# A change to a kernel

A Trainium2 kernel in Tile for eight cores. Each change is traced through the code before it is run; then its result is given, and at the end why.

## The inputs

From the reference program:

~~~python
D_MODEL = 1024
BATCH = 1
SEQ = 2048
DEPTH = 1
CHUNK = 64
N_META = 16
D_MIX = 2 * D_MODEL
SB_WIDTH = D_MIX // 2
SB_HEAD_DIM = 64
SB_HEADS = SB_WIDTH // SB_HEAD_DIM
SB_QBLOCK = 128
SSD_WIDTH = D_MIX - SB_WIDTH
SSD_HEAD_DIM = 64
SSD_HEADS = SSD_WIDTH // SSD_HEAD_DIM
SSD_GROUPS = 2
SSD_HEADS_PER_GROUP = SSD_HEADS // SSD_GROUPS
SSD_STATE = 128
SSD_CONV = 4
SSD_XBC = SSD_WIDTH + 2 * SSD_GROUPS * SSD_STATE
IN_WIDTHS = (SB_WIDTH, SB_WIDTH, SB_WIDTH, SB_WIDTH, SSD_WIDTH, SSD_XBC, SSD_HEADS)
D_IN = sum(IN_WIDTHS)
EPS = 1e-5
DT_MIN = 1e-3
DT_MAX = 1e-1
kernel_name = "hybrid_stickbreak_ssd_block"
_drawn_inputs = setup_float32
def setup_float32(seed: int = 0) -> dict:
    key = jax.random.key(0)
    ks = jax.random.split(key, 13)
    nrm = jax.random.normal
    x = nrm(ks[0], (BATCH, SEQ, D_MODEL), jnp.float32)
    meta_tokens = nrm(ks[1], (N_META, D_MODEL), jnp.float32)
    norm_w = 1.0 + 0.02 * nrm(ks[2], (DEPTH, D_MODEL), jnp.float32)
    w_in = nrm(ks[3], (DEPTH, D_MODEL, D_IN), jnp.float32) * D_MODEL ** -0.5
    conv_w = nrm(ks[4], (DEPTH, SSD_CONV, SSD_XBC), jnp.float32) * SSD_CONV ** -0.5
    conv_b = 0.02 * nrm(ks[5], (DEPTH, SSD_XBC), jnp.float32)
    dt0 = jnp.exp(jax.random.uniform(ks[6], (DEPTH, SSD_HEADS), jnp.float32,
                                     minval=math.log(DT_MIN), maxval=math.log(DT_MAX)))
    dt_bias = dt0 + jnp.log(-jnp.expm1(-dt0))
    a_log = jnp.log(jax.random.uniform(ks[7], (DEPTH, SSD_HEADS), jnp.float32, minval=1.0, maxval=16.0))
    d_skip = 1.0 + 0.1 * nrm(ks[8], (DEPTH, SSD_HEADS), jnp.float32)
    sb_norm_w = 1.0 + 0.02 * nrm(ks[9], (DEPTH, SB_WIDTH), jnp.float32)
    ssd_norm_w = 1.0 + 0.02 * nrm(ks[10], (DEPTH, SSD_WIDTH), jnp.float32)
    w_out = nrm(ks[11], (DEPTH, D_MIX, D_MODEL), jnp.float32) * D_MIX ** -0.5
    final_norm_w = 1.0 + 0.02 * nrm(ks[12], (D_MODEL,), jnp.float32)
    return {"x": x, "meta_tokens": meta_tokens, "norm_w": norm_w, "w_in": w_in,
            "conv_w": conv_w, "conv_b": conv_b, "dt_bias": dt_bias, "a_log": a_log,
            "d_skip": d_skip, "sb_norm_w": sb_norm_w, "ssd_norm_w": ssd_norm_w,
            "w_out": w_out, "final_norm_w": final_norm_w}
def setup_float32(seed=0):
    import zlib
    import numpy as np
    out = dict(_drawn_inputs(seed))
    spreads = {}
    factors = {'meta_tokens': 2.964,
     'conv_b': 3.799,
     'sb_norm_w': 5.717,
     'ssd_norm_w': 5.745,
     'final_norm_w': 2.892}
    for name, (base, spread) in spreads.items():
        noise = np.random.default_rng([zlib.crc32(name.encode()), seed]).standard_normal(out[name].shape)
        drawn = base * np.exp(spread * noise) if base else spread * noise
        out[name] = jnp.asarray(drawn.astype(out[name].dtype))
    for name, factor in factors.items():
        out[name] = (out[name] * factor).astype(out[name].dtype)
    return out
def setup_inputs():
    return {k: jnp.asarray(v).astype(jnp.bfloat16) for k, v in setup_float32(0).items()}
~~~

## The kernel

This version passes the check below.

~~~python
from concourse import bass, mybir
E = mybir.EngineType
F = mybir.ActivationFunctionType
A = mybir.AluOpType
BF = mybir.dt.bfloat16
F32 = mybir.dt.float32
GROUPS = [list(range(8))]
EPS = 1e-5
CLAMP = float(2 ** 31)
def input_shard_spec():
    return {}
def kernel(tc, ins, outs):
    nc = tc.nc
    out = outs[0]
    x, meta = ins["x"], ins["meta_tokens"]
    w_in, w_out = ins["w_in"], ins["w_out"]
    pid = nc.partition_id()
    def mm(o, l, r, start, stop=True):
        nc.tensor.matmul(o, l, r, start=start, stop=stop, skip_group_check=True)
    with (
        tc.sbuf_pool(name="cst", bufs=1) as cst,
        tc.sbuf_pool(name="xp", bufs=1) as xp,
        tc.sbuf_pool(name="wk", bufs=2) as wk,
        tc.psum_pool(name="pz", bufs=3) as pz,
        tc.psum_pool(name="pf", bufs=2) as pf,
        tc.psum_pool(name="px", bufs=2) as px,
        tc.psum_pool(name="po", bufs=1) as po,
    ):
        from contextlib import ExitStack
        region = ExitStack()
        region.enter_context(tc.manual_schedule(engines={E.PE, E.Activation, E.DVE, E.Pool, E.SP}))
        def zbank():
            return pz.tile([128, 512], F32, name="z", tag="z")
        def bank(dt=F32, n=512):
            return pf.tile([128, n], dt, name="f", tag="f")
        turn = [0]
        def anyb():
            turn[0] += 1
            return zbank() if turn[0] % 5 < 3 else bank()
        defer = []
        wup = px.tile([128, 512], F32, name="wup", tag="X")
        U0, W0, C0 = 0, 36864, 36864 + 32768
        D0 = C0 + 16384
        E0 = D0 + 14720
        grp = pid // 4
        wv_in = w_in[0, :, :].rearrange("(k p) c -> p k c", p=128)
        mt = cst.tile([16, 1024], BF, name="mt")
        xres = cst.tile([128, 2, 1024], BF, name="xres")
        xt = [xp.tile([128, 1024], BF, name=f"xt{i}", offset=W0 + 2048 * i) for i in range(8)]
        nwb = cst.tile([128, 8], BF, name="nwb")
        nc.scalar.dma_start(out=mt[:], in_=meta[:, :])
        nc.scalar.dma_start(out=nwb[:], in_=ins["norm_w"][0, :].rearrange("(k p) -> p k", p=128))
        def wload(t, o, off, w):
            nc.sync.dma_start(out=t[:, :, o:o + w], in_=wv_in[:, :, bass.ds(off, w)])
        wk_t = cst.tile([128, 8, 128], BF, name="wk_t")
        wq_t = cst.tile([128, 8, 128], BF, name="wq_t")
        wv_t = cst.tile([128, 8, 128], BF, name="wv_t")
        wx_t = xp.tile([128, 8, 384], BF, name="wx_t", offset=E0)
        wg_t = xp.tile([128, 8, 258], BF, name="wg_t", offset=E0 + 6144)
        nc.sync.dma_start(out=xres[:, 1, :], in_=x[0, bass.ds(pid * 128 + 1024, 128), :])
        def xload(i):
            nc.sync.dma_start(out=xt[i][:], in_=x[0, 128 * i:128 * i + 128, :])
        for i in range(4):
            xload(i)
        wload(wk_t, 0, 1024 + pid * 128, 128)
        xload(4)
        xload(5)
        wload(wq_t, 0, pid * 128, 128)
        xload(6)
        xload(7)
        wload(wv_t, 0, 2048 + pid * 128, 128)
        wload(wx_t, 0, 5120 + pid * 128, 128)
        wload(wg_t, 0, 3072 + pid * 128, 128)
        wload(wg_t, 128, 4096 + pid * 128, 128)
        wload(wg_t, 256, 6656 + pid * 2, 2)
        cwb = cst.tile([128, 3, 4], BF, name="cwb")
        cbb = cst.tile([128, 3], BF, name="cbb")
        for i, off in enumerate([pid * 128, 1024 + grp * 128, 1280 + grp * 128]):
            nc.sync.dma_start(out=cwb[:, i, :], in_=ins["conv_w"][0, :, bass.ds(off, 128)].rearrange("a p -> p a"))
            nc.sync.dma_start(out=cbb[:, i:i + 1], in_=ins["conv_b"][0, bass.ds(off, 128)].unsqueeze(1))
        wload(wx_t, 128, 6144 + grp * 128, 128)
        wload(wx_t, 256, 6400 + grp * 128, 128)
        hv = cst.tile([128, 3, 2], BF, name="hv")
        for i, nm in enumerate(["dt_bias", "a_log", "d_skip"]):
            nc.sync.dma_start(out=hv[:, i, :], in_=ins[nm][0, bass.ds(pid * 2, 2)].partition_broadcast(128))
        nc.sync.dma_start(out=xres[:, 0, :], in_=x[0, bass.ds(pid * 128, 128), :])
        def const(name, val, sel=None, dt=BF, fill=0.0, n=128):
            t = cst.tile([128, n], dt, name=name)
            nc.gpsimd.memset(t[:], val)
            if sel is not None:
                op, base, cm, step = sel
                nc.gpsimd.affine_select(out=t[:], in_=t[:], compare_op=op, fill=fill, base=base,
                                        pattern=[[step, n]], channel_multiplier=cm)
            return t
        ident = const("ident", 1.0, (A.is_equal, 0, 1, -1))
        uT = xp.tile([128, 8, 2304], BF, name="uT", offset=U0)
        nc.gpsimd.memset(uT[:, :, 2064:2304], 0.0)
        zero = cst.tile([128, 512], BF, name="zero")
        nc.vector.memset(zero[:], 0.0)
        trA = const("trA", 1.0, (A.is_ge, 0, 1, -1))
        ntrA = const("ntrA", -1.0, (A.is_ge, 0, 1, -1))
        coA = const("coA", 1.0, (A.is_gt, 0, -1, 1))
        trS = const("trS", 1.0, (A.is_ge, 0, -1, 1))
        ones = const("ones", 1.0)
        negm = const("negm", 0.0, (A.is_ge, 0, -1, 1), fill=-1e30)
        kT = cst.tile([128, 2304], BF, name="kT")
        nc.gpsimd.memset(kT[:, 2064:2304], 0.0)
        qT = cst.tile([128, 2048], BF, name="qT")
        V = cst.tile([128, 9, 2, 128], BF, name="V")
        xr = xp.tile([128, 2067], BF, name="xr", offset=D0)
        nc.gpsimd.memset(xr[:, 0:3], 0.0)
        br = xp.tile([128, 2, 516], BF, name="br", offset=D0 + 4160)
        b0r = cst.tile([128, 19], BF, name="b0r")
        nc.gpsimd.memset(b0r[:, 0:3], 0.0)
        gz = cst.tile([128, 16, 256], BF, name="gz")
        dtr = cst.tile([128, 17, 2], F32, name="dtr")
        nc.gpsimd.memset(dtr[:], 0.0)
        wm = [cst.tile([128, 2, 128], BF, name=f"wm{h}") for h in range(2)]
        for h in range(2):
            nc.gpsimd.memset(wm[h][:], 0.0)
        cw = cst.tile([128, 3, 4], F32, name="cw")
        cb = cst.tile([128, 3], F32, name="cb")
        hvf = cst.tile([128, 3, 2], F32, name="hvf")
        cdg = cst.tile([128, 3, 4, 128], BF, name="cdg")
        sX = cst.tile([128, 2064], BF, name="sX")
        sB0 = cst.tile([128, 16], BF, name="sB0")
        sBo = cst.tile([128, 2, 512], BF, name="sBo")
        sBC = cst.tile([128, 4, 2, 512], BF, name="sBC")
        epst = cst.tile([128, 1], F32, name="epst")
        nc.vector.memset(epst[:], EPS)
        anchor = []
        def act(*a, **k):
            i_ = nc.scalar.activation(*a, **k)
            for p_ in anchor:
                tc.add_manual_dep(i_.ins, p_.ins.name,
                                  mybir.DependencyInfo(mybir.DependencyClass.NoSync, mybir.DependencyReason.DATA),
                                  reason="act tables")
            return i_
        def new_phase(table):
            return nc.scalar.preload_act_table_set(table)
        LE, SI = "natural_log_exp_and_others", "silu_and_others"
        new_phase(LE)
        def rstd_of(ssq, n, name, parts=128):
            l = wk.tile([128, n], F32, name=name + "l", tag="rsl%d" % n)
            r = wk.tile([128, n], F32, name=name + "r", tag="rsr%d" % n)
            act(l[:parts], ssq[:parts], F.Ln, scale=1.0 / 1024, bias=epst[:parts, 0:1])
            act(r[:parts], l[:parts], F.Exp, scale=-0.5)
            return r
        def sumsq(dst, src, eng, parts=128):
            if eng == 0:
                j = xp.tile([128, 1024], BF, name="junkA", offset=D0 + 10560)
                act(j[:parts], src, F.Square, accum_out=dst)
            else:
                j = xp.tile([128, 1024], BF, name="junkV", offset=D0 + 8448)
                nc.vector.scalar_tensor_tensor(j[:parts], src, 1.0, src, op0=A.mult, op1=A.mult, accum_out=dst)
        def scale_w(t, o, n):
            nc.gpsimd.tensor_tensor(t[:, :, o:o + n], t[:, :, o:o + n], nwb[:].unsqueeze(2).to_broadcast([128, 8, n]), op=A.mult)
        def copy(dst, src, eng):
            if eng == 0:
                act(dst, src, F.Copy)
            else:
                nc.vector.tensor_copy(dst, src)
        def collective(dst, src, **kw):
            with tc.collective(replica_groups=GROUPS, shared_outs=[dst], sems=1) as cc:
                (recv,) = cc.sems
                cc.remote_dma_broadcast_einops(dst, src, remote_sem=recv, **kw)
                cc.wait_inc(recv, 16, acquire=[dst])
        uo = xp.tile([128, 8, 128], BF, name="uo", offset=C0)
        srcs = {"own": (xres[:, 1, :], 128), "meta": (mt[:], 16)}
        for i in range(8):
            srcs[i] = (xt[i][:], 128)
        def norm_group(names):
            sq = wk.tile([128, 2], F32, name="sqg", bufs=3)
            for n_, nm in enumerate(names):
                src, parts = srcs[nm]
                if parts < 128:
                    nc.vector.memset(sq[:, n_:n_ + 1], 1.0)
                sumsq(sq[:parts, n_:n_ + 1], src, n_, parts)
            return sq
        def diags(names, r):
            out_ = []
            for n_, nm in enumerate(names):
                parts = srcs[nm][1]
                dg = wk.tile([128, 128], BF, name="dg", bufs=4)
                nc.vector.tensor_scalar(dg[:parts, :parts], ident[:parts, :parts], r[:parts, n_:n_ + 1], None, op0=A.mult)
                out_.append(dg)
            return out_
        def transp_group(names, dgs):
            ev = []
            for n_, nm in enumerate(names):
                src, parts = srcs[nm]
                dg = dgs[n_]
                for hf in range(2):
                    p = anyb()
                    for k in range(4):
                        kk = 4 * hf + k
                        mm(p[:, 128 * k:128 * k + parts], src[:, 128 * kk:128 * kk + 128], dg[:parts, :parts], True)
                    pv = p[:].rearrange("p (k t) -> p k t", k=4)[:, :, 0:parts]
                    if nm == "own":
                        dst = uo[:, 4 * hf:4 * hf + 4, :]
                    else:
                        t0 = 0 if nm == "meta" else 16 + 128 * nm
                        dst = uT[:, 4 * hf:4 * hf + 4, t0:t0 + parts]
                    ev.append((dst, pv, hf))
            return ev
        def later_(f):
            if defer_on[0]:
                defer.append(f)
            else:
                f()
        defer_on = [False]
        def getb():
            return bank() if defer_on[0] else anyb()
        def projT(dst, w, t0, n, eng):
            p = getb()
            for k in range(8):
                mm(p[:, :n], w[:, k, :], uT[:, k, t0:t0 + n], k == 0, k == 7)
            later_(lambda: copy(dst, p[:, :n], eng))
        def proj_v(j0, nj, eng):
            p = getb()
            for j in range(nj):
                for e in range(2):
                    o = 256 * j + 128 * e
                    b = 256 * (j0 + j) + e
                    for k in range(8):
                        mm(p[:, o:o + 128], uT[:, k, b:b + 255:2], wv_t[:, k, :], k == 0, k == 7)
            later_(lambda: copy(V[:, j0:j0 + nj, :, :], p[:, :256 * nj].rearrange("p (j e c) -> p j e c", j=nj, e=2), eng))
        def proj_k(c, eng):
            projT(kT[:, 16 + 512 * c:528 + 512 * c], wk_t, 16 + 512 * c, 512, eng)
        def proj_q(c, eng):
            projT(qT[:, 512 * c:512 * c + 512], wq_t, 16 + 512 * c, 512, eng)
        def proj_x(c, eng):
            t0 = 16 + 512 * c
            projT(xr[:, 3 + t0:515 + t0], wx_t[:, :, 0:128], t0, 512, eng)
        def conv(dst, src, i, t0, n):
            p = getb()
            for j in range(4):
                mm(p[:, :n], cdg[:, i, j, :], src[:, t0 + j:t0 + j + n], j == 0, j == 3)
            act(dst, p[:, :n], F.Silu, bias=cb[:, i:i + 1])
        def proj_g(i):
            p = getb()
            for k in range(8):
                mm(p[:, :258], uT[:, k, 16 + 128 * i:144 + 128 * i], wg_t[:, k, :], k == 0, k == 7)
            act(gz[:, i, :], p[:, :256], F.Silu)
            nc.vector.tensor_copy(dtr[:, i + 1, :], p[:, 256:258])
        G = [["own", "meta"], [0, 1], [2, 3], [4, 5], [6, 7]]
        for _ in range(16):
            mm(wup[:], zero[:, :128], zero[:], True)
        dgs = diags(G[0], rstd_of(norm_group(G[0]), 2, "rg"))
        for g_ in range(5):
            sn = norm_group(G[g_ + 1]) if g_ < 4 else None
            ev = transp_group(G[g_], dgs)
            if g_ < 4:
                dgs = diags(G[g_ + 1], rstd_of(sn, 2, "rg"))
            for e_ in ev:
                copy(*e_)
            if g_ == 0:
                collective(uT[:, :, 1040:2064], uo[:], repeat="R p k t -> S p k (R t)")
                scale_w(wk_t, 0, 128)
                scale_w(wq_t, 0, 128)
                scale_w(wv_t, 0, 128)
                scale_w(wx_t, 0, 128)
            if g_ == 2:
                projT(kT[:, 0:16], wk_t, 0, 16, 1)
                proj_k(0, 1)
            if g_ == 3:
                proj_q(0, 0)
                proj_v(0, 2, 1)
        nc.gpsimd.tensor_copy(cw[:], cwb[:])
        nc.gpsimd.tensor_copy(cb[:], cbb[:])
        nc.gpsimd.tensor_copy(hvf[:], hv[:])
        for i in range(3):
            for j in range(4):
                nc.gpsimd.tensor_scalar(cdg[:, i, j, :], ident[:], cw[:, i, j:j + 1], None, op0=A.mult)
        new_phase(SI)
        proj_k(1, 1)
        proj_q(1, 0)
        proj_v(2, 2, 1)
        projT(xr[:, 3:19], wx_t[:, :, 0:128], 0, 16, 1)
        proj_x(0, 0)
        scale_w(wg_t, 0, 258)
        proj_x(1, 1)
        scale_w(wx_t, 128, 256)
        p = bank()
        for k in range(8):
            mm(p[:16, :2], uT[:, k, 0:16], wg_t[:, k, 256:258], k == 0, k == 7)
        nc.vector.tensor_copy(dtr[:16, 0, :], p[:16, :2])
        proj_g(0)
        proj_g(1)
        conv(sX[:, 0:16], xr, 0, 0, 16)
        for c in range(2):
            conv(sX[:, 16 + 512 * c:528 + 512 * c], xr, 0, 16 + 512 * c, 512)
        for i in range(2, 8):
            proj_g(i)
        new_phase(LE)
        wo = xp.tile([128, 16, 1024], BF, name="wo", offset=W0)
        nc.sync.dma_start(out=wo[:], in_=w_out[0, :, :].rearrange("(k p) c -> p k c", p=128))
        snw_b = cst.tile([128, 16], BF, name="snw_b")
        snw = cst.tile([128, 16], F32, name="snw")
        nc.sync.dma_start(out=snw_b[:, 0:8], in_=ins["sb_norm_w"][0, :].rearrange("(k p) -> p k", p=128))
        nc.sync.dma_start(out=snw_b[:, 8:16], in_=ins["ssd_norm_w"][0, :].rearrange("(k p) -> p k", p=128))
        fw = cst.tile([128, 1024], BF, name="fw")
        nc.sync.dma_start(out=fw[:], in_=ins["final_norm_w"][:].partition_broadcast(128))
        ysend = [xp.tile([128, 8, 256], BF, name=f"ysend{i}", offset=E0 + 4096 * i) for i in range(2)]
        ubc = xp.tile([128, 8, 515], BF, name="ubc", offset=D0 + 6272)
        units = [(c, j, h) for c in range(4) for j in range(2 * c + 1, -1, -1) for h in range(2)]
        NU = len(units)
        ust = [dict() for _ in units]
        chunk = [dict(X=[None, None], O=None) for _ in range(4)]
        def st_a(u):
            c, j, h = units[u]
            hp = slice(64 * h, 64 * h + 64)
            last = j == 2 * c + 1
            e3 = wk.tile([128, 3, 528], BF, name="e3", bufs=6)
            ust[u]["e3"] = e3
            q0 = 512 * c
            for e in range(2):
                z = zbank()
                b = 256 * j + e
                if last:
                    mm(z[:, 0:272], kT[hp, b:b + 255:2], qT[hp, q0 + 240:q0 + 512], True)
                    b = 256 * j + 256 + e
                    mm(z[:, 272:288], kT[hp, b:b + 255:2], qT[hp, q0 + 496:q0 + 512], True)
                    act(e3[:, 1 - e, 240:528], z[:, 0:288], F.Exp, scale=0.125)
                else:
                    mm(z[:], kT[hp, b:b + 255:2], qT[hp, q0:q0 + 512], True)
                    act(e3[:, 1 - e, 0:512], z[:], F.Exp, scale=0.125)
        def st_sel(u):
            c, j, h = units[u]
            e3 = ust[u]["e3"]
            def sel(c0, c1, base):
                nc.gpsimd.affine_select(out=e3[:, 0:2, c0:c1], in_=e3[:, 0:2, c0:c1], compare_op=A.is_gt,
                                        fill=0.0, base=base - 1, pattern=[[1, 2], [1, c1 - c0]],
                                        channel_multiplier=-2)
            if j == 2 * c + 1:
                nc.gpsimd.memset(e3[:, 1:3, 128:240], 0.0)
                sel(240, 496, 0)
                sel(512, 528, 0)
            elif j == 2 * c:
                sel(0, 240, 16)
        def rng(u):
            c, j, h = units[u]
            return (240, 528) if j == 2 * c + 1 else (0, 512)
        def st_b(u):
            e3 = ust[u]["e3"]
            lo, hi = rng(u)
            nc.vector.tensor_scalar(e3[:, 0:2, lo:hi], e3[:, 0:2, lo:hi], CLAMP, None, op0=A.min)
            nc.vector.scalar_tensor_tensor(e3[:, 2, lo:hi], e3[:, 1, lo:hi], 1.0, e3[:, 0, lo:hi],
                                           op0=A.add, op1=A.mult)
            lg = wk.tile([128, 528], BF, name="lg", bufs=5)
            ust[u]["lg"] = lg
            nc.gpsimd.tensor_tensor(lg[:, lo:hi], e3[:, 1, lo:hi], e3[:, 2, lo:hi], op=A.add)
        def st_ln(u):
            lo, hi = rng(u)
            lg = ust[u]["lg"]
            act(lg[:, lo:hi], lg[:, lo:hi], F.Ln, bias=1.0)
        def st_tr(u):
            c, j, h = units[u]
            lg = ust[u]["lg"]
            if j == 2 * c + 1:
                X = px.tile([128, 512], F32, name="X", tag="X")
                chunk[c]["X"][h] = X
                mm(X[:], zero[:, :128], zero[:], True)
                mm(X[:, 240:512], trA[:], lg[:, 240:512], False)
                mm(X[:, 0:16], trA[:], lg[:, 512:528], False)
                mm(X[:, 496:512], ones[:], lg[:, 512:528], False)
            else:
                X = chunk[c]["X"][h]
                mm(X[:], trA[:], lg[:, 0:512], False)
        def st_q(u):
            c, j, h = units[u]
            X = chunk[c]["X"][h]
            Q = wk.tile([128, 528], BF, name="Q", bufs=3)
            ust[u]["Q"] = Q
            if j == 2 * c + 1:
                act(Q[:, 240:512], X[:, 240:512], F.Exp, scale=-1.0)
                act(Q[:, 512:528], X[:, 0:16], F.Exp, scale=-1.0)
            else:
                act(Q[:, 0:512], X[:], F.Exp, scale=-1.0)
        def st_co(u):
            c, j, h = units[u]
            X, lg = chunk[c]["X"][h], ust[u]["lg"]
            if j == 2 * c + 1:
                mm(X[:, 0:16], ntrA[:], lg[:, 512:528], False)
                mm(X[:, 240:512], coA[:], lg[:, 240:512], False)
            elif j > 0:
                mm(X[:], coA[:], lg[:, 0:512], False)
        def st_w(u):
            c, j, h = units[u]
            e3, Q = ust[u]["e3"], ust[u]["Q"]
            lo = rng(u)[0]
            nc.vector.tensor_tensor(e3[:, 1:3, lo:512], e3[:, 1:3, lo:512],
                                    Q[:, lo:512].unsqueeze(1).to_broadcast([128, 2, 512 - lo]), op=A.mult)
            if lo:
                nc.vector.tensor_tensor(wm[h][:, :, 112:128], e3[:, 1:3, 512:528],
                                        Q[:, 512:528].unsqueeze(1).to_broadcast([128, 2, 16]), op=A.mult)
        def st_av(u):
            c, j, h = units[u]
            e3 = ust[u]["e3"]
            last = j == 2 * c + 1
            if last and h == 0:
                O = po.tile([128, 512], F32, name="O", tag="O")
                chunk[c]["O"] = O
                mm(O[:], zero[:, :128], zero[:], True)
            O = chunk[c]["O"]
            o = 256 * h
            for e in range(2):
                if last:
                    mm(O[:, o + 192:o + 256], wm[h][:, e, :], V[:, j + 1, e, 64 * h:64 * h + 64], False)
                for i in range(1 if last else 0, 4):
                    mm(O[:, o + 64 * i:o + 64 * i + 64], e3[:, 1 + e, 128 * i:128 * i + 128],
                       V[:, j, e, 64 * h:64 * h + 64], False)
            if j == 0:
                s0 = 4 * (c % 2)
                nc.vector.tensor_tensor(ysend[c // 2][:, s0:s0 + 4, 64 * h:64 * h + 64],
                                        O[:, o:o + 256].rearrange("p (i d) -> p i d", d=64),
                                        gz[:, 4 * c:4 * c + 4, 64 * h:64 * h + 64], op=A.mult)
        def tick(T, fill):
            def ok(i):
                return 0 <= i < NU
            if ok(T - 5):
                st_co(T - 5)
            if ok(T - 3):
                st_tr(T - 3)
            if ok(T - 4):
                st_q(T - 4)
            if ok(T):
                st_a(T)
            if ok(T - 5):
                st_w(T - 5)
            if ok(T - 1):
                st_b(T - 1)
            if ok(T):
                st_sel(T)
            if ok(T - 2):
                st_ln(T - 2)
            now = list(defer)
            defer.clear()
            for f in now:
                f()
            for f in fill:
                f()
            if ok(T - 5):
                st_av(T - 5)
        def flush():
            for f in defer:
                f()
            defer.clear()
        ddg = cst.tile([128, 128], BF, name="ddg")
        dcol = cst.tile([128, 1], F32, name="dcol")
        nc.gpsimd.tensor_copy(dcol[0:64], hvf[0:64, 2, 0:1])
        nc.gpsimd.tensor_copy(dcol[64:128], hvf[64:128, 2, 1:2])
        nc.gpsimd.tensor_scalar(ddg[:], ident[:], dcol[:, 0:1], None, op0=A.mult)
        def sm(name, dt=F32):
            return cst.tile([128, 17, 2], dt, name=name)
        def hb(i):
            return hvf[:, i, :].unsqueeze(1).to_broadcast([128, 17, 2])
        ssd = {}
        def ssd_prelim():
            av = cst.tile([128, 2], F32, name="av")
            act(av[:], hvf[:, 1, :], F.Exp)
            nc.vector.tensor_scalar(av[:], av[:], -1.0, None, op0=A.mult)
            dv, dn, dt_ = sm("dv"), sm("dn"), sm("dt_")
            nc.vector.tensor_tensor(dv[:], dtr[:], hb(0), op=A.add)
            nc.vector.scalar_tensor_tensor(dn[:], dv[:], -1.0, dv[:], op0=A.mult, op1=A.min)
            act(dn[:], dn[:], F.Exp)
            act(dn[:], dn[:], F.Ln, bias=1.0)
            nc.vector.scalar_tensor_tensor(dt_[:], dv[:], 0.0, dn[:], op0=A.max, op1=A.add)
            nc.gpsimd.affine_select(out=dt_[:, 0, :], in_=dt_[:, 0, :], compare_op=A.is_gt, fill=0.0, base=16,
                                    pattern=[[0, 2]], channel_multiplier=-1)
            dA, ndA = sm("dA", BF), sm("ndA", BF)
            nc.vector.tensor_tensor(dA[:], dt_[:], av[:].unsqueeze(1).to_broadcast([128, 17, 2]), op=A.mult)
            nc.vector.tensor_scalar(ndA[:], dA[:], -1.0, None, op0=A.mult)
            yield
            p = bank()
            mm(p[:, 0:34], trS[:], dA[:].rearrange("p a b -> p (a b)"), True)
            mm(p[:, 64:98], ones[:], dA[:].rearrange("p a b -> p (a b)"), True)
            yield
            ac, eA, dE, cD = sm("ac"), sm("eA"), sm("dE"), sm("cD")
            nc.vector.tensor_copy(ac[:].rearrange("p a b -> p (a b)"), p[:, 0:34])
            nc.vector.tensor_tensor(dE[:].rearrange("p a b -> p (a b)"), p[:, 64:98], ac[:].rearrange("p a b -> p (a b)"), op=A.subtract)
            act(dE[:], dE[:], F.Exp)
            act(cD[:].rearrange("p a b -> p (a b)"), p[:, 64:98], F.Exp)
            act(eA[:], ac[:], F.Exp)
            ssd.update(dt_=dt_, dA=dA, ndA=ndA, eA=eA, dE=dE, cD=cD)
        hst = cst.tile([128, 128], F32, name="hst")
        def bc64(t, n0, n, parts=128):
            return t[:parts, n0:n0 + n, :].unsqueeze(3).to_broadcast([parts, n, 2, 64])
        def r4(ap, n):
            return ap.rearrange("p (n h d) -> p n h d", n=n, h=2)
        def ssd_meta():
            dt_, dE = ssd["dt_"], ssd["dE"]
            p = bank(BF, 1024)
            nc.tensor.transpose(p[:16, 0:128], sX[:, 0:16], ident[:])
            nc.tensor.transpose(p[:16, 256:384], sB0[:], ident[:])
            xd0 = wk.tile([16, 128], BF, name="xd0")
            b0 = wk.tile([16, 128], BF, name="b0")
            nc.vector.tensor_tensor(r4(xd0[:], 1), r4(p[:16, 0:128], 1), bc64(dt_, 0, 1, 16), op=A.mult)
            nc.vector.tensor_tensor(r4(xd0[:], 1), r4(xd0[:], 1), bc64(dE, 0, 1, 16), op=A.mult)
            nc.vector.tensor_copy(b0[:], p[:16, 256:384])
            p = bank()
            mm(p[:, 0:128], b0[:], xd0[:], True)
            nc.vector.tensor_copy(hst[:], p[:, 0:128])
            hcur = wk.tile([128, 128], BF, name="hb", bufs=3)
            ssd["h"] = hcur
            nc.vector.tensor_copy(hcur[:], hst[:])
        def Bt(n, i=0):
            c, o = (n - 1) // 4, 128 * ((n - 1) % 4)
            return sBC[:, c, i, o:o + 128]
        def ssd_pair(n):
            dt_, dA, ndA, eA, dE, cD = (ssd[k] for k in ("dt_", "dA", "ndA", "eA", "dE", "cD"))
            t0 = 16 + 128 * (n - 1)
            p = bank(BF, 1024)
            for a in range(2):
                ta = t0 + 128 * a
                nc.tensor.transpose(p[:, 128 * a:128 * a + 128], sX[:, ta:ta + 128], ident[:])
                nc.tensor.transpose(p[:, 256 + 128 * a:384 + 128 * a], Bt(n + a), ident[:])
            yield
            xd = wk.tile([128, 256], BF, name="xd")
            xe = wk.tile([128, 256], BF, name="xe")
            bn = wk.tile([128, 256], BF, name="bn")
            nc.vector.tensor_tensor(r4(xd[:], 2), r4(p[:, 0:256], 2), bc64(dt_, n, 2), op=A.mult)
            act(bn[:], p[:, 256:512], F.Copy)
            nc.gpsimd.tensor_tensor(r4(xe[:], 2), r4(xd[:], 2), bc64(dE, n, 2), op=A.mult)
            sg = bank()
            mm(sg[:], ident[:], negm[:].unsqueeze(1).to_broadcast([128, 4, 128]), True)
            mm(sg[:], trS[:], ndA[:, n:n + 2, :].rearrange("p a b -> p (a b)").unsqueeze(2).to_broadcast([128, 4, 128]), False)
            for a in range(2):
                for h in range(2):
                    o = 256 * a + 128 * h
                    mm(sg[:, o:o + 128], dA[:, n + a, h:h + 1].to_broadcast([128, 128]), trS[:], False)
            yield
            L = wk.tile([128, 512], BF, name="L")
            act(L[:], sg[:], F.Exp)
            cbp = bank()
            for a in range(2):
                mm(cbp[:, 128 * a:128 * a + 128], Bt(n + a), Bt(n + a, 1), True)
            for a in range(2):
                mm(cbp[:, 256 + 128 * a:384 + 128 * a], bn[:, 128 * a:128 * a + 128], xe[:, 128 * a:128 * a + 128], True)
            yield
            def hstep(a):
                for h in range(2):
                    nc.vector.scalar_tensor_tensor(hst[:, 64 * h:64 * h + 64], hst[:, 64 * h:64 * h + 64],
                                                   cD[:, n + a, h:h + 1],
                                                   cbp[:, 256 + 128 * a + 64 * h:320 + 128 * a + 64 * h], op0=A.mult, op1=A.add)
                hcur = wk.tile([128, 128], BF, name="hb", bufs=3)
                nc.vector.tensor_copy(hcur[:], hst[:])
                return hcur
            h0 = ssd["h"]
            h1 = hstep(0)
            M = wk.tile([128, 512], BF, name="M")
            nc.vector.tensor_tensor(M[:].rearrange("p (a h t) -> p a h t", a=2, h=2),
                                    L[:].rearrange("p (a h t) -> p a h t", a=2, h=2),
                                    cbp[:, 0:256].rearrange("p (a t) -> p a t", a=2).unsqueeze(2).to_broadcast([128, 2, 2, 128]),
                                    op=A.mult)
            ssd["h"] = hstep(1)
            y = bank()
            mm(y[:], zero[:, :128], zero[:], True)
            for a in range(2):
                ta = t0 + 128 * a
                mm(y[:, 128 * a:128 * a + 128], sX[:, ta:ta + 128], ddg[:], False)
            mm(y[:, 256:384], Bt(n, 1), h0[:], False)
            yield
            mm(y[:, 384:512], Bt(n + 1, 1), h1[:], False)
            for a in range(2):
                for h in range(2):
                    o = 128 * a + 64 * h
                    mm(y[:, o:o + 64], M[:, 256 * a + 128 * h:256 * a + 128 * h + 128], xd[:, o:o + 64], False)
            yield
            y1 = wk.tile([128, 256], F32, name="y1", bufs=1)
            nc.vector.tensor_tensor(r4(y1[:], 2), r4(y[:, 256:512], 2), bc64(eA, n, 2), op=A.mult)
            y2 = wk.tile([128, 256], BF, name="y2")
            nc.vector.tensor_tensor(y2[:], y1[:], y[:, 0:256], op=A.add)
            i = n - 1
            nc.gpsimd.tensor_tensor(ysend[i // 8][:, i % 8:i % 8 + 2, 128:256], y2[:].rearrange("p (a d) -> p a d", a=2),
                                    gz[:, i:i + 2, 128:256], op=A.mult)
        yrec = [xp.tile([128, 8, 256], BF, name=f"yrec{i}", offset=C0 + 4096 * i) for i in range(2)]
        fin = [xp.tile([128, 1024], BF, name=f"fin{i}", offset=C0 + 8192 + 2048 * i) for i in range(2)]
        gat = [xp.tile([128, 8, 1024], BF, name=f"gat{i}", offset=U0 + 16384 * i) for i in range(2)]
        def exchange(dst, src, **kw):
            with tc.collective(replica_groups=GROUPS, shared_outs=[dst[:]], sems=1) as cc:
                (recv,) = cc.sems
                inc = cc.remote_dma_broadcast_einops(dst[:], src[:], remote_sem=recv, **kw)
                cc.wait_inc(recv, 16, acquire=[dst[:]])
        def final(hf):
            exchange(yrec[hf], ysend[hf], rearrange="R p S c -> S p R c")
            yield
            yr = yrec[hf]
            sq = wk.tile([128, 2], F32, name="sqf")
            j0 = xp.tile([128, 8, 128], BF, name="junkA", offset=D0 + 10560)
            act(j0[:], yr[:, :, 0:128], F.Square, accum_out=sq[:, 0:1])
            j1 = xp.tile([128, 8, 128], BF, name="junkV", offset=D0 + 8448)
            nc.vector.scalar_tensor_tensor(j1[:], yr[:, :, 128:256], 1.0, yr[:, :, 128:256], op0=A.mult, op1=A.mult,
                                           accum_out=sq[:, 1:2])
            r = rstd_of(sq, 2, "rf")
            yT = xp.tile([128, 2, 8, 128], BF, name="yT", offset=D0)
            yield
            for s in range(2):
                yn = xp.tile([128, 8, 128], BF, name="yn", offset=D0 + 12672)
                nc.vector.tensor_scalar(yn[:], yr[:, :, 128 * s:128 * s + 128], r[:, s:s + 1], None, op0=A.mult)
                p = bank(BF, 1024)
                for R in range(8):
                    nc.tensor.transpose(p[:, 128 * R:128 * R + 128], yn[:, R, :], ident[:])
                copy(yT[:, s, :, :], p[:].rearrange("p (a b) -> p a b", a=8), s)
                yield
            hr = xp.tile([128, 1024], F32, name="hr", offset=D0 + 4096)
            for n in range(2):
                p = bank()
                for k in range(16):
                    mm(p[:], yT[:, k // 8, k % 8, :], wo[:, k, 512 * n:512 * n + 512], k == 0, k == 15)
                    if k == 7:
                        yield
                nc.vector.tensor_tensor(hr[:, 512 * n:512 * n + 512], p[:], xres[:, hf, 512 * n:512 * n + 512], op=A.add)
                yield
            sq = wk.tile([128, 1], F32, name="sqh")
            sumsq(sq[:, 0:1], hr[:], 0)
            r = rstd_of(sq, 1, "rh")
            nc.vector.scalar_tensor_tensor(fin[hf][:], hr[:], r[:, 0:1], fw[:], op0=A.mult, op1=A.mult)
            yield
            exchange(gat[hf], fin[hf], repeat="R p f -> S p R f")
            nc.sync.dma_start(out=out[0, 1024 * hf:1024 * hf + 1024, :].rearrange("(r p) d -> p r d", p=128), in_=gat[hf][:])
        def bc_load():
            nc.sync.dma_start(out=ubc[:], in_=uT[:, :, bass.ds((pid % 4) * 512 + 13, 515)])
            projT(b0r[:, 3:19], wx_t[:, :, 128:256], 0, 16, 1)
        def bc_proj(i, t0, n):
            p = bank()
            for k in range(8):
                mm(p[:, :n], wx_t[:, k, 128 + 128 * i:256 + 128 * i], ubc[:, k, t0:t0 + n], k == 0, k == 7)
            later_(lambda: copy(br[:, i, t0:t0 + n], p[:, :n], 1))
        early = [
            lambda: proj_k(2, 1), lambda: proj_v(4, 2, 1), lambda: (proj_q(2, 0), bc_load()),
            lambda: proj_x(2, 1), lambda: proj_x(3, 1),
            lambda: (bc_proj(0, 0, 258), bc_proj(0, 258, 257)), lambda: (bc_proj(1, 0, 258), bc_proj(1, 258, 257)),
            lambda: proj_k(3, 1), lambda: proj_v(6, 2, 1), lambda: proj_q(3, 1), lambda: proj_v(8, 1, 1),
        ]
        def wo_scale(k):
            nc.vector.tensor_scalar(wo[:, k, :], wo[:, k, :], snw[:, k:k + 1], None, op0=A.mult)
        defer_on[0] = True
        for T in range(12):
            fl = [early.pop(0)] if early else []
            if T == 3:
                fl.append(lambda: nc.vector.tensor_copy(snw[:], snw_b[:]))
            if T >= 4:
                fl.append(lambda k=2 * T - 8: (wo_scale(k), wo_scale(k + 1)))
            tick(T, fl)
        flush()
        defer_on[0] = False
        new_phase(SI)
        brec = xp.tile([128, 8, 2, 512], BF, name="brec", offset=C0)
        for i in range(2):
            conv(sBo[:, i, :], br[:, i, :], 1 + i, 0, 512)
        collective(brec[:], sBo[:], repeat="R p i t -> S p R i t")
        nc.sync.dma_start(out=sBC[:], in_=brec[:, bass.ds(grp * 4, 4), :, :])
        conv(sB0[:], b0r, 1, 0, 16)
        for c in range(2, 4):
            conv(sX[:, 16 + 512 * c:528 + 512 * c], xr, 0, 16 + 512 * c, 512)
        for i in range(8, 16):
            proj_g(i)
        anchor.append(new_phase(LE))
        region.close()
        def later():
            yield from ssd_prelim()
            yield
            ssd_meta()
            yield
            for n in (1, 3, 5, 7):
                yield from ssd_pair(n)
            yield
            fin0 = final(0)
            next(fin0)
            yield
            yield
            for n in (9, 11, 13, 15):
                for _ in ssd_pair(n):
                    yield
                    if next(fin0, 1) is None:
                        yield
            for _ in fin0:
                yield
        gen = later()
        T = 12
        while T < NU + 6:
            k = 2 if T < NU else 1
            tick(T, [lambda: next(gen, None)] * k)
            T += 1
        for _ in gen:
            pass
        for _ in final(1):
            pass
~~~

## The check

Each version is built for the chip and then run in the instruction-level simulator with its race detector on. The run must end, and the outputs must be finite and agree with the reference within bounds. A version can fail by a data race, a semaphore race, a deadlock, NaN or inf, wrong values, a read of memory that it has not written, or a refusal by the build. The simulator fills memory that was never written with NaN and refuses most reads of bytes that still belong to an earlier tile. Tile gives a tile its slot at its first write; tiles of one tag take their slots in the order in which the code first writes them, while other ready work may be reordered; a deadlock over slots is found when the kernel is built. The race detector takes semaphore waits and drains, with what follows from them, as order. Queue order serves between TensorE's matmuls and transposes, except in the row-tile case below; on another engine it does not order a compute instruction's write after an earlier compute instruction's read, whatever the distance. It also counts as data races, when nothing orders them, two engines on one PSUM bank and 32-partition quadrant, reads included; two matmuls from different row tiles of one tiling mode into one bank and quadrant; and two Pool instructions in which different Q7 cores both read or both write the same 16 partitions, the cores being counted from each operand's start partition. A wait on an engine's compute instruction covers its earlier compute instructions. Most reads of SBUF or PSUM bytes last written under another tensor's name are refused, padding included.

## Change 1, to the kernel above

~~~diff
--- before.py
+++ after.py
@@ -44,8 +44,9 @@
         E0 = D0 + 14720
         grp = pid // 4
         wv_in = w_in[0, :, :].rearrange("(k p) c -> p k c", p=128)
-        mt = cst.tile([16, 1024], BF, name="mt")
+        mt = xp.tile([16, 1024], BF, name="mt", offset=W0 + 18432)
         xres = cst.tile([128, 2, 1024], BF, name="xres")
+        xown = xp.tile([128, 1024], BF, name="xown", offset=W0 + 16384)
         xt = [xp.tile([128, 1024], BF, name=f"xt{i}", offset=W0 + 2048 * i) for i in range(8)]
         nwb = cst.tile([128, 8], BF, name="nwb")
         nc.scalar.dma_start(out=mt[:], in_=meta[:, :])
@@ -57,7 +58,7 @@
         wv_t = cst.tile([128, 8, 128], BF, name="wv_t")
         wx_t = xp.tile([128, 8, 384], BF, name="wx_t", offset=E0)
         wg_t = xp.tile([128, 8, 258], BF, name="wg_t", offset=E0 + 6144)
-        nc.sync.dma_start(out=xres[:, 1, :], in_=x[0, bass.ds(pid * 128 + 1024, 128), :])
+        nc.sync.dma_start(out=xown[:], in_=x[0, bass.ds(pid * 128 + 1024, 128), :])
         def xload(i):
             nc.sync.dma_start(out=xt[i][:], in_=x[0, 128 * i:128 * i + 128, :])
         for i in range(4):
@@ -84,6 +85,8 @@
         for i, nm in enumerate(["dt_bias", "a_log", "d_skip"]):
             nc.sync.dma_start(out=hv[:, i, :], in_=ins[nm][0, bass.ds(pid * 2, 2)].partition_broadcast(128))
         nc.sync.dma_start(out=xres[:, 0, :], in_=x[0, bass.ds(pid * 128, 128), :])
+        for i in range(2):
+            nc.sync.dma_start(out=xres[64 * i:64 * i + 64, 1, :], in_=x[0, bass.ds(pid * 64 + 1024 + 512 * i, 64), :])
         def const(name, val, sel=None, dt=BF, fill=0.0, n=128):
             t = cst.tile([128, n], dt, name=name)
             nc.gpsimd.memset(t[:], val)
@@ -124,7 +127,7 @@
         cdg = cst.tile([128, 3, 4, 128], BF, name="cdg")
         sX = cst.tile([128, 2064], BF, name="sX")
         sB0 = cst.tile([128, 16], BF, name="sB0")
-        sBo = cst.tile([128, 2, 512], BF, name="sBo")
+        sBo = xp.tile([128, 2, 512], BF, name="sBo", offset=E0)
         sBC = cst.tile([128, 4, 2, 512], BF, name="sBC")
         epst = cst.tile([128, 1], F32, name="epst")
         nc.vector.memset(epst[:], EPS)
@@ -166,7 +169,7 @@
                 cc.remote_dma_broadcast_einops(dst, src, remote_sem=recv, **kw)
                 cc.wait_inc(recv, 16, acquire=[dst])
         uo = xp.tile([128, 8, 128], BF, name="uo", offset=C0)
-        srcs = {"own": (xres[:, 1, :], 128), "meta": (mt[:], 16)}
+        srcs = {"own": (xown[:], 128), "meta": (mt[:], 16)}
         for i in range(8):
             srcs[i] = (xt[i][:], 128)
         def norm_group(names):
@@ -301,7 +304,9 @@
         nc.sync.dma_start(out=snw_b[:, 8:16], in_=ins["ssd_norm_w"][0, :].rearrange("(k p) -> p k", p=128))
         fw = cst.tile([128, 1024], BF, name="fw")
         nc.sync.dma_start(out=fw[:], in_=ins["final_norm_w"][:].partition_broadcast(128))
-        ysend = [xp.tile([128, 8, 256], BF, name=f"ysend{i}", offset=E0 + 4096 * i) for i in range(2)]
+        ysA = xp.tile([128, 8, 2, 128], BF, name="ysA", offset=E0)
+        ysD = xp.tile([128, 8, 2, 64], BF, name="ysD", offset=E0 + 4096)
+        ysBC = [xp.tile([128, 8, 64], BF, name=f"ysBC{i}", offset=E0 + 6144 + 1024 * i) for i in range(2)]
         ubc = xp.tile([128, 8, 515], BF, name="ubc", offset=D0 + 6272)
         units = [(c, j, h) for c in range(4) for j in range(2 * c + 1, -1, -1) for h in range(2)]
         NU = len(units)
@@ -411,10 +416,21 @@
                     mm(O[:, o + 64 * i:o + 64 * i + 64], e3[:, 1 + e, 128 * i:128 * i + 128],
                        V[:, j, e, 64 * h:64 * h + 64], False)
             if j == 0:
-                s0 = 4 * (c % 2)
-                nc.vector.tensor_tensor(ysend[c // 2][:, s0:s0 + 4, 64 * h:64 * h + 64],
+                if h == 0:
+                    chunk[c]["yb"] = wk.tile([128, 4, 128], BF, name="yb")
+                yb = chunk[c]["yb"]
+                nc.vector.tensor_tensor(yb[:, :, 64 * h:64 * h + 64],
                                         O[:, o:o + 256].rearrange("p (i d) -> p i d", d=64),
                                         gz[:, 4 * c:4 * c + 4, 64 * h:64 * h + 64], op=A.mult)
+        def st_out(c):
+            yb = chunk[c]["yb"]
+            p = bank(BF, 1024)
+            for i in range(4):
+                nc.tensor.transpose(p[:, 128 * i:128 * i + 128], yb[:, i, :], ident[:])
+            if c < 2:
+                nc.vector.tensor_copy(ysA[:, 4 * c:4 * c + 4, 0, :], p[:, 0:512].rearrange("p (i t) -> p i t", i=4))
+            else:
+                nc.vector.tensor_copy(ysBC[c - 2][:].rearrange("p s t -> p (s t)"), p[:, 0:512])
         def tick(T, fill):
             def ok(i):
                 return 0 <= i < NU
@@ -442,6 +458,8 @@
                 f()
             if ok(T - 5):
                 st_av(T - 5)
+            if ok(T - 6) and units[T - 6][1:] == (0, 1) and units[T - 6][0] < 3:
+                st_out(units[T - 6][0])
         def flush():
             for f in defer:
                 f()
@@ -572,53 +590,99 @@
             y2 = wk.tile([128, 256], BF, name="y2")
             nc.vector.tensor_tensor(y2[:], y1[:], y[:, 0:256], op=A.add)
             i = n - 1
-            nc.gpsimd.tensor_tensor(ysend[i // 8][:, i % 8:i % 8 + 2, 128:256], y2[:].rearrange("p (a d) -> p a d", a=2),
-                                    gz[:, i:i + 2, 128:256], op=A.mult)
-        yrec = [xp.tile([128, 8, 256], BF, name=f"yrec{i}", offset=C0 + 4096 * i) for i in range(2)]
-        fin = [xp.tile([128, 1024], BF, name=f"fin{i}", offset=C0 + 8192 + 2048 * i) for i in range(2)]
-        gat = [xp.tile([128, 8, 1024], BF, name=f"gat{i}", offset=U0 + 16384 * i) for i in range(2)]
-        def exchange(dst, src, **kw):
-            with tc.collective(replica_groups=GROUPS, shared_outs=[dst[:]], sems=1) as cc:
-                (recv,) = cc.sems
-                inc = cc.remote_dma_broadcast_einops(dst[:], src[:], remote_sem=recv, **kw)
-                cc.wait_inc(recv, 16, acquire=[dst[:]])
-        def final(hf):
-            exchange(yrec[hf], ysend[hf], rearrange="R p S c -> S p R c")
-            yield
-            yr = yrec[hf]
-            sq = wk.tile([128, 2], F32, name="sqf")
-            j0 = xp.tile([128, 8, 128], BF, name="junkA", offset=D0 + 10560)
-            act(j0[:], yr[:, :, 0:128], F.Square, accum_out=sq[:, 0:1])
-            j1 = xp.tile([128, 8, 128], BF, name="junkV", offset=D0 + 8448)
-            nc.vector.scalar_tensor_tensor(j1[:], yr[:, :, 128:256], 1.0, yr[:, :, 128:256], op0=A.mult, op1=A.mult,
-                                           accum_out=sq[:, 1:2])
-            r = rstd_of(sq, 2, "rf")
-            yT = xp.tile([128, 2, 8, 128], BF, name="yT", offset=D0)
-            yield
-            for s in range(2):
-                yn = xp.tile([128, 8, 128], BF, name="yn", offset=D0 + 12672)
-                nc.vector.tensor_scalar(yn[:], yr[:, :, 128 * s:128 * s + 128], r[:, s:s + 1], None, op0=A.mult)
-                p = bank(BF, 1024)
+            yg = wk.tile([128, 2, 128], BF, name="yg")
+            nc.gpsimd.tensor_tensor(yg[:], y2[:].rearrange("p (a d) -> p a d", a=2), gz[:, i:i + 2, 128:256], op=A.mult)
+            yield
+            p = bank(BF, 1024)
+            for a in range(2):
+                nc.tensor.transpose(p[:, 128 * a:128 * a + 128], yg[:, a, :], ident[:])
+            if i < 8:
+                act(ysA[:, i:i + 2, 1, :], p[:, 0:256].rearrange("p (i t) -> p i t", i=2), F.Copy)
+            else:
+                s0, m = 2 * (i % 4), (i - 8) // 4
+                act(ysD[:, s0:s0 + 4, m, :], p[:, 0:256].rearrange("p (i t) -> p i t", i=4), F.Copy)
+        yrA = xp.tile([128, 8, 2, 128], BF, name="yrA", offset=C0)
+        yrD = xp.tile([128, 8, 2, 64], BF, name="yrD", offset=C0 + 4096)
+        yrBC = xp.tile([128, 8, 2, 64], BF, name="yrBC", offset=C0 + 6144)
+        finA = xp.tile([128, 1024], BF, name="finA", offset=C0 + 8192)
+        finBC = xp.tile([128, 1024], BF, name="finBC", offset=C0 + 10240)
+        gatA = xp.tile([128, 8, 1024], BF, name="gatA", offset=U0)
+        gatBC = xp.tile([128, 8, 1024], BF, name="gatBC", offset=U0 + 16384)
+        hrA = xp.tile([128, 1024], F32, name="hrA", offset=D0)
+        hrBC = xp.tile([128, 1024], F32, name="hrBC", offset=D0 + 4096)
+        sqA = xp.tile([128, 8, 2, 128], BF, name="sqA", offset=D0 + 8192)
+        sqBC = xp.tile([128, 8, 2, 64], BF, name="sqBC", offset=D0 + 8192)
+        sqD = xp.tile([128, 8, 2, 64], BF, name="sqD", offset=D0 + 12288)
+        def proj_out(lhs, M, k0, n):
+            p = bank()
+            for R in range(8):
+                mm(p[:M, :], lhs(R), wo[:, k0 + R, 512 * n:512 * n + 512], R == 0, R == 7)
+            return p
+        def rms_of(sqs, M):
+            q = bank()
+            for m, f in enumerate(sqs):
                 for R in range(8):
-                    nc.tensor.transpose(p[:, 128 * R:128 * R + 128], yn[:, R, :], ident[:])
-                copy(yT[:, s, :, :], p[:].rearrange("p (a b) -> p a b", a=8), s)
+                    mm(q[:M, m:m + 1], f(R), ones[:, 0:1], R == 0, R == 7)
+            n = len(sqs)
+            r = wk.tile([128, 2], F32, name="rfin")
+            act(r[:M, 0:n], q[:M, 0:n], F.Ln, scale=1.0 / 1024, bias=epst[:M, 0:1])
+            act(r[:M, 0:n], r[:M, 0:n], F.Exp, scale=-0.5)
+            return r
+        def finish(hr, fin, gat, P, row0, nrow):
+            s2 = wk.tile([128, 2], F32, name="s2")
+            act(fin[P, 0:512], hr[P, 0:512], F.Square, accum_out=s2[P, 0:1])
+            nc.vector.scalar_tensor_tensor(fin[P, 512:1024], hr[P, 512:1024], 1.0, hr[P, 512:1024], op0=A.mult, op1=A.mult,
+                                           accum_out=s2[P, 1:2])
+            r = wk.tile([128, 1], F32, name="rh")
+            nc.vector.tensor_tensor(r[P, :], s2[P, 0:1], s2[P, 1:2], op=A.add)
+            act(r[P, :], r[P, :], F.Ln, scale=1.0 / 1024, bias=epst[P, 0:1])
+            act(r[P, :], r[P, :], F.Exp, scale=-0.5)
+            nc.vector.scalar_tensor_tensor(fin[P, :], hr[P, :], r[P, 0:1], fw[P, :], op0=A.mult, op1=A.mult)
+            yield
+            collective(gat[P, :, :], fin[P, :], repeat="R p f -> S p R f")
+            nc.sync.dma_start(out=out[0, row0:row0 + 8 * nrow, :].rearrange("(r p) d -> p r d", p=nrow), in_=gat[P, :, :])
+        def final_a():
+            collective(yrA[:], ysA[:], rearrange="R p S m t -> S p R m t")
+            yield
+            act(sqA[:, :, 0, :], yrA[:, :, 0, :], F.Square)
+            nc.gpsimd.tensor_tensor(sqA[:, :, 1, :], yrA[:, :, 1, :], yrA[:, :, 1, :], op=A.mult)
+            yield
+            r = rms_of([lambda R: sqA[:, R, 0, :], lambda R: sqA[:, R, 1, :]], 128)
+            for m in (1, 0):
+                for n in range(2):
+                    p = proj_out(lambda R: yrA[:, R, m, :], 128, 8 * m, n)
+                    o = slice(512 * n, 512 * n + 512)
+                    nc.vector.scalar_tensor_tensor(hrA[:, o], p[:], r[:, m:m + 1], xres[:, 0, o] if m else hrA[:, o],
+                                                   op0=A.mult, op1=A.add)
+                    yield
+            yield from finish(hrA, finA, gatA, slice(0, 128), 0, 128)
+        def final_d():
+            collective(yrD[:], ysD[:], rearrange="R p S m t -> S p R m t")
+            yield
+            act(sqD[:], yrD[:], F.Square)
+            yield
+            r = rms_of([lambda R: sqD[:, R, :, :].rearrange("p m t -> p (m t)")], 128)
+            for n in range(2):
+                p = proj_out(lambda R: yrD[:, R, :, :].rearrange("p m t -> p (m t)"), 128, 8, n)
+                o = slice(512 * n, 512 * n + 512)
+                nc.vector.scalar_tensor_tensor(hrBC[:, o], p[:], r[:, 0:1], xres[:, 1, o], op0=A.mult, op1=A.add)
                 yield
-            hr = xp.tile([128, 1024], F32, name="hr", offset=D0 + 4096)
+        def final_bc(i):
+            collective(yrBC[:, :, i, :], ysBC[i][:], rearrange="R p S t -> S p R t")
+            yield
+            M, P = 64 + 64 * i, slice(64 * i, 64 * i + 64)
+            nc.vector.tensor_tensor(sqBC[:, :, i, :], yrBC[:, :, i, :], yrBC[:, :, i, :], op=A.mult)
+            def lhs(t):
+                return lambda R: t[:, R, 0:i + 1, :].rearrange("p m t -> p (m t)")
+            ps_ = []
             for n in range(2):
-                p = bank()
-                for k in range(16):
-                    mm(p[:], yT[:, k // 8, k % 8, :], wo[:, k, 512 * n:512 * n + 512], k == 0, k == 15)
-                    if k == 7:
-                        yield
-                nc.vector.tensor_tensor(hr[:, 512 * n:512 * n + 512], p[:], xres[:, hf, 512 * n:512 * n + 512], op=A.add)
+                ps_.append(proj_out(lhs(yrBC), M, 0, n))
+                if n == 0:
+                    r = rms_of([lhs(sqBC)], M)
+                o = slice(512 * n, 512 * n + 512)
+                nc.vector.scalar_tensor_tensor(hrBC[P, o], ps_[n][P, :], r[P, 0:1], hrBC[P, o], op0=A.mult, op1=A.add)
                 yield
-            sq = wk.tile([128, 1], F32, name="sqh")
-            sumsq(sq[:, 0:1], hr[:], 0)
-            r = rstd_of(sq, 1, "rh")
-            nc.vector.scalar_tensor_tensor(fin[hf][:], hr[:], r[:, 0:1], fw[:], op0=A.mult, op1=A.mult)
-            yield
-            exchange(gat[hf], fin[hf], repeat="R p f -> S p R f")
-            nc.sync.dma_start(out=out[0, 1024 * hf:1024 * hf + 1024, :].rearrange("(r p) d -> p r d", p=128), in_=gat[hf][:])
+            yield from finish(hrBC, finBC, gatBC, P, 1024 + 512 * i, 64)
         def bc_load():
             nc.sync.dma_start(out=ubc[:], in_=uT[:, :, bass.ds((pid % 4) * 512 + 13, 515)])
             projT(b0r[:, 3:19], wx_t[:, :, 128:256], 0, 16, 1)
@@ -666,24 +730,31 @@
             for n in (1, 3, 5, 7):
                 yield from ssd_pair(n)
             yield
-            fin0 = final(0)
-            next(fin0)
+            fa = final_a()
+            next(fa)
             yield
             yield
             for n in (9, 11, 13, 15):
                 for _ in ssd_pair(n):
                     yield
-                    if next(fin0, 1) is None:
+                    if next(fa, 1) is None:
                         yield
-            for _ in fin0:
+            for _ in fa:
                 yield
+            yield from final_d()
         gen = later()
         T = 12
         while T < NU + 6:
-            k = 2 if T < NU else 1
-            tick(T, [lambda: next(gen, None)] * k)
+            tick(T, [lambda: next(gen, None)] * 2)
             T += 1
-        for _ in gen:
+            if T - 6 == 24:
+                fb = final_bc(0)
+            if T - 6 >= 24:
+                for _ in gen:
+                    pass
+                next(fb, None)
+        for _ in fb:
             pass
-        for _ in final(1):
+        st_out(3)
+        for _ in final_bc(1):
             pass
~~~

### Trace

1. Diff in order.
 - `mt` moves to xp at W0+18432, and the new `xown` sits at W0+16384 (2048 bytes each).
 - The early x load goes to `xown`. `xres[:, 1, :]` is loaded later by two 64-row DMAs.
 - `sBo` moves from cst to xp at `offset=E0` ([128,2,512] bf16).
 - `ysend` is replaced by `ysA` (E0), `ysD` (E0+4096) and `ysBC` (E0+6144, E0+7168).
 - `st_av` writes `yb` (wk, 2 bufs). The new `st_out` transposes it through a tag-"f" bank into `ysA` or `ysBC`, and `tick` calls it for c < 3.
 - `ssd_pair` gains one yield, a `yg` tile, two transposes and a ScalarE copy into `ysA` or `ysD`.
 - The tail becomes `final_a`, `final_d` and `final_bc`, with new tiles at C0, U0 and D0.
 - The drive loop runs two fills per tick and steps `fb` from T = 30.

2. Early inputs. `xt[7]` ends at W0+16384, `xown` ends at W0+18432 and `mt` ends at W0+20480. `wo` takes W0 to W0+32768 only after the norm groups have read all of them in program order. `srcs["own"]` is now `xown[:]`, which its own DMA writes. These close.

3. Row split of `xres[:, 1, :]`. Partitions 0–63 hold rows 1024+64·pid and partitions 64–127 hold rows 1536+64·pid. `final_bc(i)` uses `P = slice(64*i, 64*i+64)` and stores from row 1024+512·i with `p=nrow`=64. The rows match.

4. Unit indices. c=0 has 2·2=4 units (0–3), c=1 has 8 (4–11), c=2 has 12 (12–23) and c=3 has 16 (24–39), so NU=40. `units[T - 6][1:] == (0, 1)` holds at indices 3, 11 and 23, giving `st_out(0)` at T=9, `st_out(1)` at T=17 and `st_out(2)` at T=29. The `yb` writes come from `st_av(T-5)` at T=7 and T=8 for c=0, so `yb` is full by T=9.

5. Does `st_out(0)` starve the "f" banks at T=9? The bank held from T=8 (`proj_v(6,2)`) is evacuated by the `now` loop. `proj_q(3,1)` takes one bank with its copy deferred, and `st_out` takes the freed one and evacuates it immediately. Two banks suffice. The transposes are bf16 into contiguous bf16 halves with aligned pairs, the layout for which the Trainium skill's PSUM page gives each element its own address.

6. SSD indices. For n=9,11,13,15, i is 8,10,12,14, so s0 = 0,4,0,4 and m = 0,0,1,1. `ysD[:, s0:s0+4, m, :]` is filled once per quarter, and 256 columns split as 4×64. For i < 8, `ysA[:, i:i+2, 1, :]` covers all eight slots.

7. Old occupants of E0. `wx_t` is 8·384·2 = 6144 bytes at E0, and `wg_t` is 4128 bytes at E0+6144. The last readers of `wx_t` are the `bc_proj` fills at T=5 and T=6, before `st_out(0)` at T=9. `ysD` and `ysBC` are first written well after `proj_g(15)`. Against the weights the placement is ordered.

8. Does `sBo` at E0 meet `ysA` at E0? `ysA` is [128,8,2,128] bf16: 512 bytes per slot, 4096 bytes in all. At T=9, inside `for T in range(12)`, `st_out(0)` runs `nc.vector.tensor_copy(ysA[:, 4 * c:4 * c + 4, 0, :], ...)` with c=0. It touches bytes E0+0..255, +512..767, +1024..1279 and +1536..1791.
 After that loop comes `flush()`, then `conv(sBo[:, i, :], br[:, i, :], 1 + i, 0, 512)`. `sBo` is 2·512·2 = 2048 bytes, E0 to E0+2048: exactly slots 0–3 of `ysA`. The overlap is therefore real, and `sBo` is first written while `ysA` is half filled.

9. Is `ysA` finished by then? No. `st_out(1)` writes it at T=17, the four SSD pairs write `ysA[:, i:i+2, 1, :]` in the second loop, and `collective(yrA[:], ysA[:], ...)` reads it.
 The generator yields 3 times through prelim and the next yield, once after `ssd_meta`, 4·6 times in the pairs and once more, 29 in all. `final_a` therefore starts on call 30, at T=26. The lifetime of `ysA` runs from T=9 to T=26, with `sBo` wholly between T=11 and T=12.

10. What results? `sBo` gets its place at its first write, the ScalarE Silu in `conv`, and that place belongs to `ysA` until the last accessor of `ysA` is done. Those accessors lie after the `sBo` write: on ScalarE, `act(ysA[:, i:i + 2, 1, :], ...)` comes later in the order fixed by `tc.manual_schedule(engines={E.PE, E.Activation, E.DVE, E.Pool, E.SP})`. They also depend on `sBo` as data: the pairs transpose `Bt(n)` from `sBC`, which comes from `brec`, the broadcast of `sBo`.
 So `sBo` waits for the release of `ysA`, and that release waits for work that needs `sBo`. This cycle does not depend on scheduling freedom.

11. Could the explicit offset let `sBo` be placed without waiting? Then `st_out(0)`'s results would be overwritten under another name, and the send of `ysA` would read bytes last written as `sBo`, which is refused (G). The code showing how offset tiles are released is not printed. Neither reading passes. In the passing version `sBo` lay in cst, and `ysend[0]`, first written at T=7, shared E0 only with the finished `wx_t`.

12. Remaining tail. `sqA` (D0+8192, 4096 bytes) is last read in `rms_of` of `final_a`, before `sqBC` reuses it. `sqD` at D0+12288 is disjoint from both. `hrA` at D0 to D0+4096 follows the last conv read of `xr`. `fb` first steps at T=30, after `st_out(2)` at T=29 and after `gen` is drained, so `hrBC` already holds the `final_d` sum. `st_out(3)` precedes `final_bc(1)`. In `final_bc`, M is 64 and then 128, and `yrBC[:, R, 0:2, :]` has both halves received by the second run. `proj_out` for n=0, then `rms_of`, take two banks, and n=1 reuses the second after its ScalarE read. No further fault is found.

13. Weighing. The one fault is the interleaved lifetime of `ysA` and `sBo` on E0 to E0+2048, certain on every schedule because the T=9 write, the `sBo` convs and the later `ysA` accesses are fixed in that order. It should first appear while the build assigns space: `sBo` waits for `ysA`, whose release lies behind `sBo`. The forecast is a deadlock, with a refused stale read as the less likely form.

Verdict before the run: it deadlocks (chance of passing: 3 in 100).

### Result

The version deadlocked.

~~~text
concourse.bass_interp.DeadlockException: Deadlock detected!
Tile X_1538 (needed by I-1539, InstMatmult from kernel.py::19) is waiting for a slot of tag 'X' (without tag= or offset=, a tile's tag is its name) of pool 'px' (bufs=2); all of that tag's slots are held by X_1033, X_1077.
Tile O_1674 (needed by I-1675, InstMatmult from kernel.py::19) is waiting for a slot of tag 'O' (without tag= or offset=, a tile's tag is its name) of pool 'po' (bufs=1); all of that tag's slots are held by O_1175.
Tile sBo_225 (needed by I-1273, InstActivation from kernel.py::136) is waiting for a slot of tag 'offset=100736 bytes=2048 bufs=1 align_bytes=32' of pool 'xp' (bufs=1); live tiles on the bytes of that tag's free slots: ysA_733.
Tile z_1303 (needed by I-1304, InstMatmult from kernel.py::19) is waiting for a slot of tag 'z' (without tag= or offset=, a tile's tag is its name) of pool 'pz' (bufs=3); all of that tag's slots are held by z_1268, z_1291, z_1297.
If the tiles on a line above must be live at the same time, raise bufs= for their tag or give some of them another tag.
If tiles on the same bytes must be live at the same time, give one of them other bytes, for example with offset= or a larger ring window.
Core 0, ins I-1279, InstActivation from kernel.py::136 deadlocked waiting for instruction I-1273, InstActivation from kernel.py::136 to start in instruction I-1279
Core 0, ins I-1282, InstRemoteDMABroadcastHostgenTriggerAnt from kernel.py::169 deadlocked waiting for instruction I-1273, InstActivation from kernel.py::136 to complete in instruction I-1282
Core 0, ins I-1282, InstRemoteDMABroadcastHostgenTriggerAnt from kernel.py::169 deadlocked waiting for instruction I-1279, InstActivation from kernel.py::136 to complete in instruction I-1282
Core 0, ins I-1283, InstRemoteWaitInc from kernel.py::170 deadlocked waiting for instruction I-1282, InstRemoteDMABroadcastHostgenTriggerAnt from kernel.py::169 to complete in instruction I-1283
[cut]
~~~

## Trying a fix

Step 10 found it: `sBo_225`, needed by I-1273, waits for 2048 bytes at offset 100736, which is E0, held by `ysA_733`. The `sBo` offset line set it off. Bytes free between T=6 and `final_a` are required; D0+8448, vacated by `ubc`, supplies them inside `xp`.

~~~diff
--- before.py
+++ after.py
@@ -128,5 +128,5 @@
         sX = cst.tile([128, 2064], BF, name="sX")
         sB0 = cst.tile([128, 16], BF, name="sB0")
-        sBo = xp.tile([128, 2, 512], BF, name="sBo", offset=E0)
+        sBo = xp.tile([128, 2, 512], BF, name="sBo", offset=D0 + 8448)
         sBC = cst.tile([128, 4, 2, 512], BF, name="sBC")
         epst = cst.tile([128, 1], F32, name="epst")
~~~

`sBo` now takes D0+8448 to D0+10496. `ubc` is last read at T=6, `xr` and `br` end below D0+6272, and `sqA` is first written after the broadcast of `sBo` has fed the SSD pairs. No pool grows, and `sBo` leaves `ysA` alone. The remaining risk is a fault in the long new tail, which the deadlock kept from running: the half-partition collectives, the `f` banks or the 64-row results. The recount found none there. Chance of passing: 84 in 100.

The patched version passed the check.

The run confirms that 2048 bytes at D0+8448 end the deadlock and that no second fault in the new tail fails the check; the patched version was not run on a chip. The patch cures the fault: `sBo` and `ysA` no longer share bytes. It gives up no part of the change, since `sBo` stays in `xp`. The try asks for more than is needed: the bytes have to be free only from the `sBo` convs, after T=11, until the broadcast has read `sBo`. By the same count D0+6272, also inside `ubc`, should serve as well, but it was not run.

## Why change 1 failed

The rule that decides the case is that a tile gets its bytes at its first write, and only once the live tiles on them are released; it comes from the check's statement and the message. Before the change `sBo` lay in `cst`, on bytes that no `xp` tile shares, so its first write waited for nothing at E0.

On a chip. The build stops while the instructions are being ordered, so no program exists and nothing reaches a chip.

The trace in hindsight. The forecast was right. Steps 8 to 10 decided it: the overlap, the span of `ysA` from T=9 to T=26, and the data path from `sBo` back to the pairs.

Two details are false, and neither changes the forecast. Step 8 calls `ysA` half filled when `sBo` is first written, but `st_out(0)` has then written 4·256 = 1024 of its 4096 bytes, a quarter. Step 10 says that `tc.manual_schedule` fixes the place of the pairs' `act(ysA[:, i:i + 2, 1, :], ...)`, but the pairs are written after `region.close()`, outside that region; the data path from `sBo` to the pairs, which step 10 also gives, closes the cycle alone.

Step 11 left open whether an offset tile is placed without waiting, resting on unprinted release code. The message settles it: such a tile waits for live tiles on its bytes. Step 12 found no second fault, and the patched version, which differs only in the `sBo` offset, passed.

To carry over. When a tile is moved onto another tile's bytes, compare first write and last access of both in program order. If the second is first written inside the first's life, and a later access of the first, read or write, has to wait for the second's write, by data or by a fixed order, the build cannot place it.
